# A change to a kernel

A Trainium2 kernel in raw Bass. Each change is traced through the code before it is run; then its result is given, and at the end why.

## The inputs

From the reference program:

~~~python
D_MODEL = 1024
BATCH = 1
SEQ = 1024
DEPTH = 1
GRID_W = 64
CTX_LEN = 256
HY_WIDTH = D_MODEL // 4
NA_HEAD_DIM = 64
NA_WIDTH = D_MODEL // 2
NA_HEADS = NA_WIDTH // NA_HEAD_DIM
LRU_WIDTH = D_MODEL // 4
LRU_BLOCKS = 4
MIX_WIDTH = HY_WIDTH + NA_WIDTH + LRU_WIDTH
IN_WIDTH = 3 * HY_WIDTH + 3 * NA_WIDTH + 2 * LRU_WIDTH
HY_ORDER = 2
HY_SHORT_CONV = 3
HY_BANDS = 16
HY_EMB = 2 * HY_BANDS + 1
HY_FILTER_HIDDEN = 64
HY_FAST_DECAY = 0.3
HY_SLOW_DECAY = 1.5
HY_DECAY_TARGET = 1e-2
NA_WIN_ROWS = 8
NA_WIN_COLS = 16
NA_COL_BLOCK = 16
NA_KEY_COLS = 32
LRU_CONV = 4
LRU_C = 8.0
D_FF = -(-8 * D_MODEL // (3 * 256)) * 256
RMS_EPS = 1e-6
NEG_INF = -1e30
kernel_name = 'hybrid_hyena_natten_rglru_diffusion_block'
~~~

The reference program's inputs, by name, type and shape:

~~~text
x: float32 [1, 1024, 1024]
c: float32 [1, 1024]
ctx: float32 [1, 256, 1024]
c_ctx: float32 [1024]
ada_w: float32 [1, 1024, 6144]
ada_b: float32 [1, 6144]
g_mix_pre: float32 [1, 1024]
g_mix_post: float32 [1, 1024]
g_ffn_pre: float32 [1, 1024]
g_ffn_post: float32 [1, 1024]
w_in: float32 [1, 1024, 2816]
w_out: float32 [1, 1024, 1024]
hy_conv_w: float32 [1, 3, 768]
hy_conv_b: float32 [1, 768]
hy_f_w1: float32 [1, 33, 64]
hy_f_b1: float32 [1, 64]
hy_f_w2: float32 [1, 64, 64]
hy_f_b2: float32 [1, 64]
hy_f_w3: float32 [1, 64, 1024]
hy_f_freq: float32 [1, 2, 64]
hy_bias: float32 [1, 2, 256]
na_rpb: float32 [1, 8, 15, 31]
lru_conv_w: float32 [1, 4, 256]
lru_conv_b: float32 [1, 256]
lru_wa: float32 [1, 2, 4, 64, 64]
lru_ba: float32 [1, 2, 256]
lru_wi: float32 [1, 2, 4, 64, 64]
lru_bi: float32 [1, 2, 256]
lru_lam: float32 [1, 2, 256]
ffn_w_gu: float32 [1, 1024, 5632]
ffn_w_down: float32 [1, 2816, 1024]
~~~

## The kernel

This version passes the check below. Parts that the changes do not touch are left out, as marked.

~~~python
import math
from contextlib import ExitStack
import numpy as np
import concourse.bass as bass
from concourse import mybir
F32 = mybir.dt.float32
F32R = mybir.dt.float32r
ALU = mybir.AluOpType
ACT = mybir.ActivationFunctionType
AX = mybir.AxisListType.X
ds = bass.ds
P = 128
D = 1024
SEQ = 1024
CTX = 256
KT = D // P
HALF = 512
GRID_W = 64
# ... lines 19 to 24 left out
FT = FF // P
ALL = CTX + SEQ
NEG = -1e30
EPS = 1e-6
# ... lines 29 to 31 left out
J_OUT, J_PRE = 0, 16
# ... lines 33 to 42 left out
TURNS = ((0, 2), (2, 6), (6, 10))
RESTS_POOL = ((0, 1, 2), (0, 1, 2), (0, 2))
# ... lines 45 to 51 stand in the diff
def lat_jobs():
    out = [(fi, *THIRDS[c]) for c in range(3) for fi in range(2)]
# ... lines 54 to 57 left out
FIRST = [min(j for j, job in enumerate(JOBS) if job[0] == fi) for fi in range(len(FEATS))]
LAST = [max(j for j, job in enumerate(JOBS) if job[0] == fi) for fi in range(len(FEATS))]
# ... lines 60 to 94 left out
    for rb, kind, _ in TABLES:
# ... lines 96 to 125 left out
    for kind, (rb, cols, local_first) in enumerate(TABLES):
# ... lines 127 to 129 left out
BLOCKS_Q = blocks()
# ... lines 131 to 135 left out
def program(nc, A, out):
    ctx = ExitStack()
    with ctx:
        base = 16512
        def at(name, off, shape, dt=F32):
            return nc.alloc_sbuf_tensor_at(name, [P] + list(shape), dt, offset=base + off)
        def sem(name):
            return ctx.enter_context(nc.semaphore(name))
        P_HY, P_Q, P_KV, P_XG, H_, S_, SM = 24576, 49152, 65536, 116736, 124928, 157696, 206848
        arena = nc.alloc_sbuf_tensor("arena", [P, 212832 // 4], F32)
        raw = at("raw", 0, [2, D])
        w_hi = at("w_hi", 8192, [2, D], F32R)
        w_lo = at("w_lo", 16384, [2, D], F32R)
# ... lines 149 to 183 left out
        dec = at("dec", S_ + 40960, [KT, HY])
        xin = [at(f"xin{r}", a, [D]) for r, a in enumerate((90112, 94208, 98304, 102400, 114688, 118784))]
        late_tiles = [at("late0", H_ + 30720, [2, ALL]), at("late1", H_ + 71680, [2, ALL])]
        def xin_all(n):
            return late_tiles[n - 8][:, :, 6 * P:10 * P] if n >= 8 else xin[n % 6][:].rearrange("p (a c) -> p a c", a=2)
# ... lines 189 to 195 stand in the diff
        l_i = [at("l_i0", P_KV + 5120, [ALL]), at("l_i1", V_ + 15360, [ALL])]
        l_a = [at("l_a0", P_KV + 10240, [ALL]), at("l_a1", P_Q, [ALL])]
# ... lines 198 to 202 left out
        fx = at("fx", P_HY, [90, HY])
# ... lines 204 to 214 left out
        tb = [at("tb0", S_ + 36864, [T_COLS]), at("tb1", V_, [T_COLS])]
        vtm = at("vtm", S_, [4, 18, P])
        ada1 = at("ada1x", V_ + 10752, [2, D])
        pr = at("pr", P_KV + 40960, [2, 2, 640])
        pT = at("pT", P_HY + 8192, [2, 2, 5, P])
        zpad = at("zpad", H_ + 26624, [BIAS_R * BIAS_C])
        x1h = [at("x1a", S_, [KT, HALF]), at("x1b", S_ + 16384, [KT, HALF])]
        yo = [at("yo0", H_, [KT, HALF]), at("yo1", P_KV + 16384, [KT, HALF])]
# ... lines 223 to 243 stand in the diff
        u1 = at("u1", S_ + 32768, [KT, HALF])
        sq1 = at("sq1", P_KV, [KT, HALF])
        T_OFF = (40960, 57344, 73728, 24576, 90112)
        t_hi = [at(f"t_hi{r}", a, [4, HALF], F32R) for r, a in enumerate(T_OFF)]
        t_lo = [at(f"t_lo{r}", a + 8192, [4, HALF], F32R) for r, a in enumerate(T_OFF)]
        tsum = at("tsum", 106496, [2, 4, HALF])
        st1 = at("st1", S_, [2, HALF])
        st2 = at("st2", S_ + 4096, [2, HALF])
        whi = [at(f"whi{r}", S_ + 8192 + 2048 * r if r < 4 else S_, [HALF], F32R) for r in range(NP)]
# ... lines 253 to 259 left out
        c22 = at("c22", S_ + 2048, [HALF])
        th0 = at("th0", H_ + 12288, [HALF])
        th1 = at("th1", H_ + 14336, [HALF])
        ab = [at("ab0", H_ + 16384, [HALF]), at("ab1", H_ + 18432, [HALF])]
        a0f = at("a0f", H_ + 20480, [2, HALF])
# ... lines 265 to 271 stand in the diff
            n = -(-n // 32) * 32
            t = at(name, so[0], shape)
# ... lines 274 to 276 left out
        ident = small("ident", [P])
        ones = small("ones", [P])
# ... lines 279 to 289 left out
        gffn = small("gffn", [KT])
        dsh = small("dsh", [4])
        ssq = small("ssq", [10])
        rx = small("rx", [10])
# ... lines 294 to 296 left out
        var4 = small("var4", [4])
        vcol = small("vcol", [4])
        rcol = small("rcol", [4])
        rstd4 = small("rstd4", [4])
# ... lines 301 to 303 left out
        ps = ctx.enter_context(nc.psum_tensor("ps", [P, 8, 512], F32))
        raw_ld = [sem("raw_ld0"), sem("raw_ld1")]
        hi_done, lo_done, job_done, acc_free = sem("hi_done"), sem("lo_done"), sem("job_done"), sem("acc_free")
# ... lines 307 to 325 left out
        achain = sem("achain")
        cols_ps, cols_ok = sem("cols_ps"), sem("cols_ok")
        silt_ok, sil_ok, silp_ok = sem("silt_ok"), sem("sil_ok"), sem("silp_ok")
        f_ps, f_arg, f_sin = sem("f_ps"), sem("f_arg"), sem("f_sin")
        k_ps, k_abs, k_eo, k_fix, kc_ok = [sem(n) for n in ("k_ps", "k_abs", "k_eo", "k_fix", "kc_ok")]
        amix_ok = sem("amix_ok")
        x_sq, x_rs, x_sqrt, x_n, x_tp, x_mod, x_hi, x_lo = [sem("x_" + n) for n in ("sq", "rs", "sqrt", "n", "tp", "mod", "hi", "lo")]
        lw_ld, l_conv, l_gp, l_gate, l_dve, l_act, l_done, lam_a, lam_d = [
            sem(n) for n in ("lw_ld", "l_conv", "l_gp", "l_gate", "l_dve", "l_act", "l_done", "lam_a", "lam_d")]
        c_ok, c_tp, c_ev, z_ok, z_tp, z_ev = [sem(n) for n in ("c_ok", "c_tp", "c_ev", "z_ok", "z_tp", "z_ev")]
        mask_ld, rz_ok, rz_ld, rp_ld, rs_ld, v_tp, v_ev, kl_ok, t_ok, qk_done, mx_ok, exp_ok, t_done, pt_a, pv_done, ot_free, modp, tz_ok = [
            sem(n) for n in ("mask_ld", "rz_ok", "rz_ld", "rp_ld", "rs_ld", "v_tp", "v_ev", "kl_ok", "t_ok", "qk_done",
                             "mx_ok", "exp_ok", "t_done", "pt_a", "pv_done", "ot_free", "modp", "tz_ok")]
        g_ld = [sem("g_ld0"), sem("g_ld1")]
# ... lines 340 to 349 stand in the diff
        pc_ld, PC_LD0 = g_ld, 256
        a_out, A_OUT0 = lraw_ld, 176
# ... lines 352 to 354 left out
        cg_out, CG_OUT0 = ada_ld, 256
        p1_ps, P1_PS0 = ljob, 54
        p1_ev, P1_EV0 = lhi, 22
# ... lines 358 to 362 left out
        x1_out, X1_OUT0 = par_ld, 272
        x1_ld, X1_LD0 = flt_ld, 32
# ... lines 365 to 368 left out
        m_ev, M_EV0 = c_ok, 6
        gate_ok, GATE_OK0 = c_ev, 6
        a_ok, A_OK0 = tz_ok, 2
        a0_hi, A0_HI0 = e_hi, 8
        a0_lo, A0_LO0 = e_lod, 3
        a1_hi, A1_HI0 = l_gate, 24
        a1_lo, A1_LO0 = x_lod, 8
        y0_ps, Y0_PS0 = i2_ps, 8
        y0_d, Y0_D0 = l_done, 4
        y0_a, Y0_A0 = l_act, 10
        p1_d = nc.dram_tensor("p1_d", (FT, P, HALF), F32, kind="Internal").ap()
# ... lines 380 to 387 stand in the diff
        w_gu = A["ffn_w_gu"][0].rearrange("(k p) n -> p k n", p=P)
        w_dn = A["ffn_w_down"][0].rearrange("(k p) n -> p k n", p=P)
# ... lines 390 to 405 left out
        HS = [slice(0, HALF), slice(HALF, SEQ)]
# ... lines 407 to 409 left out
        def lat_pieces(j):
# ... lines 411 to 424 left out
            row, end = max(a - CTX, 0) // GRID_W, (z - CTX) // GRID_W
            while row < end:
                g, r = row // 4, row % 4
                n = min(4 - r, end - row)
                x0 = CTX + row * GRID_W - a
# ... lines 430 to 436 stand in the diff
            bank = ps[:, 4 + g % 4, :]
            if g < 16:
# ... lines 439 to 454 left out
        def _(sp):
# ... lines 456 to 472 left out
            sp.dma_start(ones[:], A["ones"]).then_inc(par_ld, 16)
            def raw_dma(b, J, src, nk=KT, first=False):
                if not first:
                    sp.wait_ge(lo_done, J - 1)
                sp.dma_start(raw[:, b, 0:nk * P].rearrange("p (k n) -> p k n", n=P), src).then_inc(raw_ld[b], 16)
            def phase(J0, pairs, src, begin=1):
                with sp.Fori(begin, pairs) as i:
                    for b in range(2):
                        raw_dma(b, i * 2 + (J0 + b), src(i, b))
            def pair0(J0, src):
# ... lines 483 to 489 stand in the diff
                sp.dma_start(dst[:, q, :].rearrange("p (k n) -> p k n", n=P), src).then_inc(landed[q], 16)
            def lat_raw(fi):
# ... lines 492 to 494 left out
                sp.dma_start(raw[:, fi % 2, :].rearrange("p (k n) -> p k n", n=P), w_in[:, :, f * P:(f + 1) * P]).then_inc(lraw_ld[fi % 2], 16)
            sp.dma_start(hrow[0:1, :], A["hy_bias"].rearrange("a o c -> a (o c)")).then_inc(par_ld, 16)
            def k_raw(n):
                if n >= 2:
                    sp.wait_ge(klo, n - 1)
                sp.dma_start(raw[:, n % 2, :], A["ktab"][:, n * SEQ:(n + 1) * SEQ]).then_inc(kraw_ld[n % 2], 16)
# ... lines 501 to 566 left out
            def fft_filter(o):
                for j in range(RAD):
                    dst = kf1[:, j] if o else kf0[0][:, j] if j < 6 else kf0[1][:, j - 6]
# ... lines 570 to 615 left out
            for q in range(4):
                sp.dma_start(xr2[0][:, q, :], x_tok[q * P:(q + 1) * P, :]).then_inc(xr_ld, 16)
            phase(J_OUT, 4, src_o, 2)
            pair0(J_OUT + 8, src_o)
            sp.wait_ge(m_lo, 15)
            for q in range(4):
                sp.dma_start(xr2[1][:, q, :], x_tok[(4 + q) * P:(5 + q) * P, :]).then_inc(xr_ld, 16)
            phase(J_OUT + 8, 4, src_o)
            def gate_dma(f):
# ... lines 625 to 631 stand in the diff
            def cg_store(f):
                sp.wait_ge(c_eva, C_EVA0 + f + 1)
                sp.dma_start(cg_d[f], st2[:, f % 2, :]).then_inc(cg_out[f % 2], 16)
# ... lines 635 to 658 left out
            def act0_dma(i):
                if i >= 2:
                    sp.wait_ge(a0_lo, A0_LO0 + i - 1)
                sp.wait_ge(a_out[0], A_OUT0 + 16 * (i + 1))
                sp.dma_start(a0f[:, i % 2, :], act_d[0, i]).then_inc(a0_ld[i % 2], 16)
            def act1_dma(i):
                if i < 4:
                    sp.wait_ge(a_ok, A_OK0 + 2 * FT)
                else:
                    sp.wait_ge(a1_lo, A1_LO0 + i - 3)
                sp.wait_ge(a_out[1], A_OUT0 + 16 * (i + 1))
                sp.dma_start(a1f[:, i % 4, :], act_d[1, i]).then_inc(a1_ld[i % 4], 16)
            gate_dma(0)
            gate_dma(1)
            sp.wait_ge(n_x1, KT)
            sp.dma_start(x1_d, x1h[0][:].rearrange("p k n -> p (k n)")).then_inc(x1_out, 16)
            for f in range(FT):
                if f >= 2:
# ... lines 677 to 684 stand in the diff
            cg_store(FT - 2)
# ... lines 686 to 688 left out
            for u in range(FT):
                if 1 <= u < FT - 1:
                    first_dma(u + 1)
                if u + 2 < FT:
# ... lines 693 to 698 stand in the diff
                    act0_dma(2)
                act_store(u, 0)
# ... lines 701 to 730 stand in the diff
                act.wait_ge(raw_ld[b], half * 16 + 16)
                if not isinstance(J, int) or J >= 2:
                    act.wait_ge(job_done, J - 1)
                act.activation(w_hi[:, b, :], raw[:, b, :], ACT.Copy).then_inc(hi_done, 1)
# ... lines 735 to 737 left out
            def mean_square(n):
                place = SQUARES.index(n)
# ... lines 740 to 800 left out
            def head_of(J):
                split(J, J // 2, J % 2)
# ... lines 803 to 966 left out
            for g in VALUES_ACT:
                act.wait_ge(v_tp, g + 1)
                dst, src = value_tiles(g)
                act.activation(dst, src, ACT.Copy).then_inc(v_ev, 1)
            for n in range(33):
                if n < 32:
                    kind = BLOCKS_Q[n % 8][2]
                    L = BLOCKS_Q[n % 8][3] + CTX
                    for e in range(2):
# ... lines 976 to 978 left out
                        if n == e == 0:
                            act.wait_ge(z_tp, 1)
                            dst, src = mixed_channels(0)
# ... lines 982 to 1009 left out
            def root(N):
                act.wait_ge(n_var, N + 1)
                act.activation(vcol[:], vcol[:], ACT.Sqrt).then_inc(n_sqrt, 1)
# ... lines 1013 to 1016 left out
            def x1_squares(h, ks):
                dst = sq1 if h else x1sq
# ... lines 1019 to 1066 left out
            def gate_silu(u, h):
# ... lines 1068 to 1072 left out
                else:
                    act.wait_ge(m_ev, M_EV0 + 6 * u + 6)
# ... lines 1075 to 1077 left out
            def act0_head(i):
                act.wait_ge(a0_ld[i % 2], A0_LD0 + 16 * (i // 2 + 1))
                if i >= 2:
                    act.wait_ge(job_done, J_DN + i - 1)
                act.activation(a0h[:, i % 2, :], a0f[:, i % 2, :], ACT.Copy).then_inc(a0_hi, 1)
            def act1_head(i):
                act.wait_ge(a1_ld[i % 4], A1_LD0 + 16 * (i // 4 + 1))
# ... lines 1085 to 1094 stand in the diff
                if f == 8:
                    input_sums(0)
                if f >= 19:
                    for r in ((0, 1, 2), (3,), (4,))[f - 19]:
# ... lines 1099 to 1106 stand in the diff
                else:
                    act0_head(0)
                    act0_head(1)
                gate_silu(u, 1)
            for i in range(FT + 1):
                if 0 < i < FT:
                    head_of(J_DN + i + 1)
                    if i + 1 < FT:
# ... lines 1115 to 1154 stand in the diff
                pool.wait_ge(hi_done, i * 2 + (J0 + b + 1))
                pool.tensor_tensor(w_lo[:, b, :], raw[:, b, :], w_hi[:, b, :].bitcast(F32), ALU.subtract).then_inc(lo_done, 1)
            pool.memset(zpad[0:HEADS, :], 0.0).then_inc(rz_ok, 1)
            pool.memset(silp[:], 0.0).then_inc(silp_ok, 1)
            def rest_of(J):
                rest(0, J - J % 2, J % 2)
# ... lines 1161 to 1259 left out
            for f in range(FT):
                rest_of(J_PRE + f)
# ... lines 1262 to 1264 left out
            for u in range(FT):
                if u:
                    for r in range(NP):
# ... lines 1268 to 1275 stand in the diff
                def __init__(self):
                    self.n, self.i, self.per = 0, None, 0
                def __call__(self, ins):
                    ins.then_inc(dchain, 1)
                    self.n += 1
                    dve.wait_ge(dchain, self.n if self.i is None else self.i * self.per + self.n)
# ... lines 1282 to 1678 left out
            for g in VALUES_DVE:
                dve.wait_ge(v_tp, g + 1)
                dst, src = value_tiles(g)
# ... lines 1682 to 1684 left out
            for n in range(34):
                if n < 32:
# ... lines 1687 to 1691 left out
                    for e in range(2):
                        dve.wait_ge(t_ok, 12 * hp + 2 * kind + e + 1)
                        dve.tensor_tensor_reduce(out=pr[:, n % 2, e, 0:L + CTX], in0=s_flat(e, kind), in1=tb[e][:, at0:at0 + L + CTX],
                                                 scale=-1.0, scalar=3.0e38, op0=ALU.add, op1=ALU.min,
                                                 accum_out=amin[:, n % 2, e:e + 1]).then_inc(mx_ok, 1)
                    if n == 0:
                        dve.wait_ge(z_tp, 2)
                        dst, src = mixed_channels(1)
# ... lines 1700 to 1717 left out
            def add_square(v, k, acc, tmp):
                link(dve.tensor_tensor(acc[:] if k == 0 else tmp[:], v, v, ALU.mult))
                if k:
                    link(dve.tensor_tensor(acc[:], acc[:], tmp[:], ALU.add))
            def variance_of(N):
                dve.wait_ge(n_ps, N + 1)
                dve.tensor_scalar(vcol[:], ps[:, SUM_BANK[N], 0:4], 1.0 / D, EPS, ALU.mult, ALU.add).then_inc(n_var, 1)
            def inverse_root(N):
                dve.wait_ge(n_sqrt, N + 1)
                dve.reciprocal(rcol[:], vcol[:]).then_inc(n_rc, 1)
                dve.wait_ge(n_rb, N_RB0 + N + 1)
            def rstd_of(N):
                variance_of(N)
                inverse_root(N)
            def add_mixed(h, k):
                T = KT * h + k
                link(dve.scalar_tensor_tensor(a_f[:], yo[h][:, k, :], gmix[:, k:k + 1], rstd[2 * h], ALU.mult, ALU.mult))
# ... lines 1735 to 1741 stand in the diff
                    dve.wait_ge(n_sq, KT * h + k + 1)
                    link(dve.tensor_tensor(nrm[:], src[:, 0, :] if k == 1 else nrm[:], src[:, k, :], ALU.add))
            def ffn_input(k):
                dve.scalar_tensor_tensor(u0[:, k, :], x1h[0][:, k, :], affn[:, k:k + 1], rstd[1], ALU.mult, ALU.mult).then_inc(n_h, 1)
            def ffn_rest(k):
                dve.wait_ge(n_h, k + 1)
                dve.wait_ge(n_hh, k + 1)
                dve.scalar_tensor_tensor(hb_lo[:, k, :], u0[:, k, :], mod[:, 24 + k, 0:1], hb_hi[:, k, :].bitcast(F32),
                                         ALU.add, ALU.subtract).then_inc(n_hl, 1)
# ... lines 1751 to 1753 left out
            dve.nop().then_inc(n_sum, 1)
# ... lines 1755 to 1849 left out
            for u in range(FT):
# ... lines 1851 to 1877 left out
                dve.tensor_tensor(c12[:], x, ps[:, base + 2, :], ALU.add).then_inc(m_ev, 1)
# ... lines 1879 to 1882 left out
            for i in range(FT + 1):
                if i and i + 1 < FT:
                    dve.wait_ge(a0_hi, A0_HI0 + i + 2)
                    dve.tensor_tensor(a0l[:, (i + 1) % 2, :], a0f[:, (i + 1) % 2, :], a0h[:, (i + 1) % 2, :].bitcast(F32),
                                      ALU.subtract).then_inc(a0_lo, 1)
# ... lines 1888 to 1935 stand in the diff
                pe.wait_ge(hi_done, J + 1)
                for i_, k in enumerate(order or range(nk)):
                    if ready:
                        ready(k)
                    for n, x in enumerate(rhs(k)):
                        pe.matmul(dst, w_hi[:, b, k * P:(k + 1) * P], x, start=start and i_ == 0 and n == 0, stop=False)
                if between:
                    between()
                pe.wait_ge(lo_done, J + 1)
                for k in range(nk):
                    ins = pe.matmul(dst, w_lo[:, b, k * P:(k + 1) * P], rhs(k)[0], start=False, stop=stop and k == nk - 1)
                ins.then_inc(job_done, 1)
                return ins
# ... lines 1949 to 2087 left out
            def lat_job(j, between=None):
                fi, a, z = JOBS[j]
                b = fi % 2
                dst = ps[:, j % 2, 0:z - a]
# ... lines 2092 to 2178 left out
            def scores(n):
# ... lines 2180 to 2186 left out
                for i, (q_, k_) in enumerate(((qh[b], kh[b]), (qh[b], kl[b]), (ql[b], kh[b]))):
                    for part in range(2):
                        for e in range(2):
                            hh = slice(64 * e, 64 * e + 64)
                            if part == 0:
                                rhs = k_[hh, CTX + 256 * rb:CTX + 256 * rb + KROWS * GRID_W].rearrange("p (g k) -> p g k", g=3)[:, :, 4 * BLOCK_COLS[cb]:4 * (BLOCK_COLS[cb] + w)]
                                dst = ps[:, 2 * e, 512 - L:512] if local_first else ps[:, 2 * e + 1, 0:L]
                            else:
                                rhs = k_[hh, 0:CTX]
                                dst = ps[:, 2 * e + 1, 0:CTX] if local_first else ps[:, 2 * e, 512 - CTX:512]
# ... lines 2197 to 2224 left out
            def turn(u):
                b, kind = u % 2, BLOCKS_Q[u % 8][2]
# ... lines 2227 to 2276 left out
            def sum_over_features(N, acc):
                pe.wait_ge(n_sum, N + 1)
                for q in range(4):
                    ins = pe.matmul(ps[:, SUM_BANK[N], q:q + 1], acc[:, q * P:(q + 1) * P], ones[:, 0:1], start=True, stop=True)
                ins.then_inc(n_ps, 1)
            def spread_root(N):
                pe.wait_ge(n_rc, N_RC0 + N + 1)
                for q in range(4):
                    ins = pe.matmul(ps[:, ROOT_BANK[N], q * P:(q + 1) * P], rcol[:, q:q + 1].broadcast_to([P, P]), ident[:], start=True, stop=True)
                ins.then_inc(n_rb, 1)
# ... lines 2287 to 2325 left out
            def first_half(f, s):
                b, J, dst = f % 2, J_PRE + f, ps[:, 4 * s + f % 2, :]
# ... lines 2328 to 2357 left out
            def pair_product(u, r):
                dst = ps[:, 2 + 3 * (u % 2) + (0, 1, 2, 0, 2)[r], :]
# ... lines 2360 to 2363 left out
                if u == 1 and r == 0:
                    pe.wait_ge(c_eva, C_EVA0 + FT)
                    pe.wait_ge(n_var, 4)
                if r >= 3:
                    pe.wait_ge(m_ev, M_EV0 + 6 * u + (2 if r == 3 else 4))
                pe.wait_ge(wh_ok, WH_OK0 + NP * u + r + 1)
                for j in range(4):
                    if u == 0:
                        pe.wait_ge(tl_ok, TL_OK0 + NP * j + r + 1)
                    for x in (t_hi[r], t_lo[r]):
                        pe.matmul(dst, whi[r][:, j * P:(j + 1) * P], x[:, j, :], start=j == 0 and x is t_hi[r], stop=False)
                pe.wait_ge(wl_ok, WL_OK0 + NP * u + r + 1)
# ... lines 2376 to 2474 stand in the diff
        'lru_lam', 'ffn_w_gu', 'ffn_w_down']
def kernel(**inputs):
# ... lines 2477 to 2488 left out
~~~

## The check

Each version is built for the chip and then run in the instruction-level simulator with its race detector on. The run must end, and the outputs must be finite and agree with the reference within bounds. A version can fail by a data race, a semaphore race, a deadlock, NaN or inf, wrong values, a read of memory that it has not written, or a refusal by the build. The simulator fills memory that was never written with NaN and refuses most reads of bytes that still belong to an earlier tile. The race detector takes semaphore waits and drains, with what follows from them, as order. Queue order serves between TensorE's matmuls and transposes, except in the row-tile case below; on another engine it does not order a compute instruction's write after an earlier compute instruction's read, whatever the distance. It also counts as data races, when nothing orders them, two engines on one PSUM bank and 32-partition quadrant, reads included; two matmuls from different row tiles of one tiling mode into one bank and quadrant; and two Pool instructions in which different Q7 cores both read or both write the same 16 partitions, the cores being counted from each operand's start partition. A wait on an engine's compute instruction covers its earlier compute instructions. Most reads of SBUF or PSUM bytes last written under another tensor's name are refused, padding included.

## Change 1, to the kernel above

~~~diff
--- before.py
+++ after.py
@@ -45,7 +45,9 @@
 J_DN = J_PRE + FT
 J_D2 = J_DN + FT
 NP = 5
-M_LAST = (2, 3, 0, 1, 4, 5, 6, 7)
+LATE = 4
+TURN_UNIT = 3
+PIECES = (("a", 0), ("a", 1), ("b", 0), ("b", 1), ("b", 2), ("b", 3), ("a", 2), ("a", 3), ("g", 0))
 FEATS = (18, 19, 20, 21) + tuple(range(6)) + tuple(range(10, 18)) + tuple(range(6, 10))
 THIRDS = ((0, 448), (448, 896), (896, ALL))
 HALVES = ((CTX, CTX + HALF), (CTX + HALF, ALL))
@@ -189,7 +191,6 @@
         def xin_cols(n, k):
             return xin_all(n)[:, k // 4, (k % 4) * P:(k % 4 + 1) * P]
         xstat = [at(f"xstat{r}", a, [D]) for r, a in enumerate((S_ + 32768, S_ + 36864, H_ + 12288))]
-        xres = at("xres", S_ + 32768, [2, D])
         V_ = P_KV + 20480
         l_u = [at("l_u0", V_, [ALL]), at("l_u1", V_ + 5120, [ALL])]
         l_r = [at("l_r0", P_KV, [ALL]), at("l_r1", V_ + 10240, [ALL])]
@@ -223,21 +224,20 @@
         hm_hi = [at(f"hm_hi{k}", P_KV + 2048 * k, [HALF], F32R) for k in range(KT)]
         hm_lo = [at(f"hm_lo{k}", 81920 + 2048 * k if k < 2 else H_ + 14336 + 2048 * k, [HALF], F32R) for k in range(KT)]
         xr2 = [at("xr2", P_HY + 8192, [4, D]), at("xr3", P_HY + 24576, [4, D])]
-        yd = at("yd", S_ + 32768, [KT, HALF])
+        yd = at("yd", S_ + 32768, [4, D])
         hb3_hi = at("hb3_hi", S_ + 32768, [KT, HALF], F32R)
         hb3_lo = at("hb3_lo", P_KV + 32768, [KT, HALF], F32R)
         ysq = at("ysq", S_ + 16384, [HALF])
         yacc = at("yacc", S_ + 18432, [HALF])
         x1sq = at("x1sq", H_ + 16384, [KT, HALF])
-        ost = at("ost", S_ + 32768, [4, D])
-        x1t = at("x1t", H_, [4, D])
-        yta = at("yta", H_ + 16384, [4, HALF])
-        ydg = at("ydg", H_ + 24576, [2, HALF])
+        grow = at("grow", S_ + 4096, [D])
+        x1t0 = [at("x1t0", S_ + 8192, [2, D]), at("x1t1", H_ + 8192, [2, D])]
         a_hi = at("a_hi", P_HY, [FT, HALF], F32R)
         a_lo = at("a_lo", P_HY + 45056, [FT, HALF], F32R)
         F0 = P_HY + 90112
-        g_t = at("g_t", F0, [HALF])
-        sq = at("sq", F0, [2, HALF])
+        wl_hi = [at(f"wl_hi{n}", P_HY + 4096 * n, [D], F32R) for n in range(LATE)]
+        wl_lo = [at(f"wl_lo{n}", P_HY + 45056 + 4096 * n, [D], F32R) for n in range(LATE)]
+        sq = at("sq", F0, [D])
         a_f = at("a_f", F0 + 4096, [HALF])
         nrm = at("nrm", F0 + 8192, [HALF])
         u0 = at("u0", P_HY, [KT, HALF])
@@ -265,7 +265,6 @@
         a0h = at("a0h", H_ + 24576, [2, HALF], F32R)
         a0l = at("a0l", H_ + 28672, [2, HALF], F32R)
         a1f = at("a1f", H_, [4, HALF])
-        sqf = at("sqf", H_ + 28672, [HALF])
         so = [SM]
         def small(name, shape):
             n = 4 * int(np.prod(shape))
@@ -340,10 +339,11 @@
         rpad = nc.dram_tensor("rpad", (HEADS, BIAS_R, BIAS_C), F32, kind="Internal").ap()
         rskew = nc.dram_tensor("rskew", (HEADS, 16, BIAS_R, 32), F32, kind="Internal").ap()
         m_ld, n_sum, y_sq = sem("m_ld"), sem("n_sum"), sem("y_sq")
-        m_hi, m_lo, xr_ld, t_ev, n_sq, n_ps, n_var, n_sqrt, n_fin, n_tp, n_x1, n_h, n_hh, n_hl, t_tp, y_add = [
-            sem(n) for n in ("m_hi", "m_lo", "xr_ld", "t_ev", "n_sq", "n_ps", "n_var", "n_sqrt", "n_fin",
-                             "n_tp", "n_x1", "n_h", "n_hh", "n_hl", "t_tp", "y_add")]
-        dn_free = sem("dn_free")
+        m_hi, m_lo, xr_ld, t_ev, n_sq, n_ps, n_var, n_sqrt, n_tp, n_x1, n_h, n_hh, n_hl, t_tp = [
+            sem(n) for n in ("m_hi", "m_lo", "xr_ld", "t_ev", "n_sq", "n_ps", "n_var", "n_sqrt",
+                             "n_tp", "n_x1", "n_h", "n_hh", "n_hl", "t_tp")]
+        xp_ld = [sem("xp_ld0"), sem("xp_ld1")]
+        xt_out = [sem("xt_out0"), sem("xt_out1")]
         n_rc, N_RC0 = f1_ps, 8
         n_rb, N_RB0 = f1_cp, 8
         raw2_ld, RAW2_LD0 = kspec_ld, 128
@@ -380,8 +380,9 @@
         cg_d = nc.dram_tensor("cg_d", (FT, P, HALF), F32, kind="Internal").ap()
         act_d = nc.dram_tensor("act_d", (2, FT, P, HALF), F32, kind="Internal").ap()
         x1_d = nc.dram_tensor("x1_d", (P, KT * HALF), F32, kind="Internal").ap()
+        x1t_d = nc.dram_tensor("x1t_d", (4, P, D), F32, kind="Internal").ap()
         late_ld = [sem("late_ld0"), sem("late_ld1")]
-        o_tp, o_ev, st_out = sem("o_tp"), sem("o_ev"), [sem("st_out0"), sem("st_out1")]
+        o_ev, st_out = sem("o_ev"), [sem("st_out0"), sem("st_out1")]
         block = ctx.enter_context(nc.Block())
         w_in = A["w_in"][0].rearrange("(k p) n -> p k n", p=P)
         w_out = A["w_out"][0].rearrange("(k p) n -> p k n", p=P)
@@ -430,7 +431,7 @@
                 out.append((lat[:, g, r:r + n, :], src[:, x0:x0 + n * GRID_W].rearrange("p (r c) -> p r c", c=GRID_W), 1.0))
                 row += n
             return out
-        SUM_BANK, ROOT_BANK = (6, 7, 6, 6, 0), (7, 6, 6, 6, 1)
+        SUM_BANK, ROOT_BANK = (6, 7, 6, 6), (7, 6, 6, 6)
         def turn_bank(T):
             return 2 + T % 4 if T < KT else (2, 3, 7)[(T - KT) % 3]
         def value_tiles(g):
@@ -483,7 +484,6 @@
                 for b in range(2):
                     raw_dma(b, J0 + b, src(0, b), first=J0 == 0)
             src_o = lambda i, b: w_out[:, :, ds((i * 2 + b) * P, P)]
-            src_d = lambda j: w_dn[:, j % 3 * KT:min(j % 3 * KT + KT, FT), j // 3 * P:(j // 3 + 1) * P]
             def ada_dma(dst, q, n, src, landed):
                 if n is not None:
                     sp.wait_ge(mod_rd, n)
@@ -625,7 +625,18 @@
                 raw_dma(f % 2, J_PRE + f, w_gu[:, :, f * P:(f + 1) * P])
             def rows_dma(i):
                 sp.wait_ge(lo_done, J_DN + i - 1)
-                sp.dma_start(raw[:, i % 2, :], w_dn[:, i, :]).then_inc(raw_ld[i % 2], 16)
+                sp.dma_start(raw[:, i % 2, :], w_dn[:, i % FT, :]).then_inc(raw_ld[i % 2], 16)
+            def piece_dma(q):
+                if q < 2:
+                    sp.wait_ge(lo_done, J_DN)
+                    sp.wait_ge(x1_out, X1_OUT0 + 16)
+                else:
+                    sp.wait_ge(xt_out[q % 2], 16)
+                sp.dma_start(raw[:, q % 2, :].rearrange("p (k n) -> p k n", n=P),
+                             x1_d.rearrange("p (k n) -> p k n", n=HALF)[:, :, q * P:(q + 1) * P]).then_inc(xp_ld[q % 2], 16)
+            def piece_store(q):
+                sp.wait_ge(t_ev, PIECES.index(("a", q)) + 1)
+                sp.dma_start(x1t_d[q], raw[:, q % 2, :]).then_inc(xt_out[q % 2], 16)
             def p1_store(f):
                 sp.wait_ge(p1_ev, P1_EV0 + f + 1)
                 sp.dma_start(p1_d[f], st1[:, f % 2, :]).then_inc(p1_out[f % 2], 16)
@@ -677,8 +688,6 @@
                     cg_store(f - 2)
                 if f + 2 < FT:
                     gate_dma(f + 2)
-                else:
-                    rows_dma(f + 2 - FT)
                 p1_store(f)
                 if f in (16, 18):
                     pair_dma((f - 16) // 2)
@@ -693,6 +702,13 @@
                     pair_dma(u + 2)
                 if u:
                     act_store(u - 1, 1)
+                if u in (1, 2, 7, 8):
+                    piece_dma((1, 2, 7, 8).index(u))
+                if u in (5, 6, 11, 12):
+                    piece_store((5, 6, 11, 12).index(u))
+                if u in (17, 18):
+                    sp.wait_ge(xt_out[u - 17], 32)
+                    rows_dma(u - 17)
                 if u in (2, 3):
                     act0_dma(u - 2)
                 if u == FT - 1:
@@ -701,30 +717,26 @@
             act_store(FT - 1, 1)
             act1_dma(0)
             act1_dma(1)
-            sp.wait_ge(x1_out, X1_OUT0 + 16)
-            for i in range(FT):
-                if i + 2 < FT:
-                    rows_dma(i + 2)
-                    if i + 3 < FT:
-                        act0_dma(i + 3)
-                    act1_dma(i + 2)
-                else:
-                    raw_dma(i % 2, J_DN + i + 2, src_d(i + 2 - FT))
-                if 3 <= i < 3 + KT:
-                    c = (i - 3) * HALF
-                    sp.dma_start(x1h[0][:, i - 3, :], x1_d[:, c:c + HALF]).then_inc(x1_ld, 16)
             def outputs(q):
                 sp.wait_ge(o_ev, q + 1)
-                sp.dma_start(out[0, q * P:(q + 1) * P, :], xres[:, q % 2, :]).then_inc(st_out[q % 2], 16)
-            for j in range(2, 24):
-                raw_dma(j % 2, J_D2 + j, src_d(j), FT - 2 * KT if j % 3 == 2 else KT)
-                if j in (11, 14, 17, 20):
-                    outputs((j - 11) // 3)
+                sp.dma_start(out[0, q * P:(q + 1) * P, :], yd[:, q, :]).then_inc(st_out[q % 2], 16)
+            for i in range(2 * FT - 2):
+                rows_dma(i + 2)
+                if i + 3 < FT:
+                    act0_dma(i + 3)
+                if i + 2 < FT:
+                    act1_dma(i + 2)
+                if 3 <= i < 7:
+                    q = i - 3
+                    sp.dma_start(x1t0[q // 2][:, q % 2, :], x1t_d[q]).then_inc(x1_ld, 16)
+                if FT + 5 <= i < FT + 9:
+                    outputs(i - FT - 5)
             for q in range(4):
-                sp.wait_ge(o_ev, 5 + q)
-                sp.dma_start(out[0, (4 + q) * P:(5 + q) * P, :], ost[:, q, :]).then_inc(st_out[q % 2], 16)
+                for h in range(2):
+                    sp.wait_ge(o_ev, 5 + 2 * q + h)
+                    sp.dma_start(out[0, (4 + q) * P:(5 + q) * P, HS[h]], yd[:, q, HS[h]]).then_inc(st_out[h], 16)
             for b in range(2):
-                sp.wait_ge(st_out[b], 64)
+                sp.wait_ge(st_out[b], 96)
         @block.scalar
         def _(act):
             def split(J, half, b):
@@ -1085,10 +1097,23 @@
                 if i == 0:
                     act.wait_ge(prod, PROD0 + NP * FT)
                 act.activation(a_hi[:, i, :], a1f[:, i % 4, :], ACT.Copy).then_inc(a1_hi, 1)
+            def turned(n):
+                kind, q = PIECES[n]
+                src = ps[:, 0:2, :].rearrange("p a b -> p (a b)")
+                act.wait_ge(t_tp, n + 1)
+                if kind == "a":
+                    act.activation(raw[:, q % 2, :], src, ACT.Copy).then_inc(t_ev, 1)
+                elif kind == "b":
+                    act.activation(x1h[1][:, :, q * P:(q + 1) * P], src.rearrange("p (k n) -> p k n", n=P), ACT.Copy).then_inc(t_ev, 1)
+                else:
+                    for r in range(2):
+                        act.wait_ge(cg_out[r], CG_OUT0 + 16 * FT // 2)
+                    act.activation(grow[:], src, ACT.Copy).then_inc(t_ev, 1)
             chain = {2: lambda: root(2), 3: lambda: x1_squares(1, range(4)), 4: lambda: x1_squares(1, range(4, 8)),
                      6: lambda: root(3), 9: lambda: input_sums(1), 11: lambda: input_sums(2), 13: lambda: input_sums(3)}
             for f in range(FT):
-                head_of(J_PRE + f + 1)
+                if f + 1 < FT:
+                    head_of(J_PRE + f + 1)
                 if f in chain:
                     chain[f]()
                 first_copy(f)
@@ -1099,8 +1124,10 @@
                         pair_head(0, r)
             for u in range(FT):
                 gate_silu(u, 0)
-                if u == 0:
-                    head_of(J_DN + 1)
+                if 0 <= u - TURN_UNIT < len(PIECES):
+                    turned(u - TURN_UNIT)
+                if u >= FT - 2:
+                    head_of(J_DN + u - (FT - 2))
                 if u + 1 < FT:
                     for r in range(NP):
                         pair_head(u + 1, r)
@@ -1115,40 +1142,41 @@
                         act0_head(i + 1)
                 if i:
                     act1_head(i - 1)
-            for n, m in enumerate(M_LAST[1::2]):
-                if n < 3:
-                    act.wait_ge(y0_ps, Y0_PS0 + 2 * n + 2)
+            for q in (1, 3):
+                act.wait_ge(y0_ps, Y0_PS0 + q + 1)
+                act.activation(yd[:, q, :], ps[:, 2 * q:2 * q + 2, :].rearrange("p a b -> p (a b)"), ACT.Copy).then_inc(y0_a, 1)
+            def row_squares(q):
+                if q % 2 == 0:
+                    act.wait_ge(y0_d, Y0_D0 + q // 2 + 1)
                 else:
-                    act.wait_ge(job_done, J_DN + FT)
-                act.activation(yd[:, m, :], ps[:, m, :], ACT.Copy).then_inc(y0_a, 1)
-            def x1_columns(q):
-                act.wait_ge(t_tp, q + 1)
-                act.activation(x1t[:, q, :], ps[:, 4 + 2 * (q % 2):6 + 2 * (q % 2), :].rearrange("p a b -> p (a b)"), ACT.Copy).then_inc(t_ev, 1)
-            def down_out(k):
-                act.wait_ge(job_done, J_D2 + 3 * k + 3)
-                if k >= 3:
-                    act.wait_ge(y_add, k - 2)
-                act.activation(sq[:, k % 2, :] if k else sqf[:], ps[:, 2 + k % 2, :], ACT.Square).then_inc(y_sq, 1)
-                if k >= 2:
-                    act.wait_ge(t_tp, 4 + k - 1)
-                act.activation(ydg[:, k % 2, :], ps[:, 2 + k % 2, :], ACT.Copy, scale=gffn[:, k:k + 1]).then_inc(dn_free, 1)
+                    act.wait_ge(y0_a, Y0_A0 + q // 2 + 1)
+                if q:
+                    act.wait_ge(y_sq, q)
+                act.activation(sq[:], yd[:, q, :], ACT.Square, accum_out=ssq[:, q:q + 1]).then_inc(y_sq, 1)
+            def late_head(i):
+                J, n = J_DN + i, i - (2 * FT - LATE)
+                act.wait_ge(raw_ld[J % 2], 16 * (J // 2) + 16)
+                act.wait_ge(job_done, J_D2 + 2 * n + 2)
+                act.activation(wl_hi[n][:], raw[:, J % 2, :], ACT.Copy).then_inc(hi_done, 1)
             act.activation(arec[:, 0, :], ones[:, 0:2], ACT.Sqrt)
-            act.wait_ge(a1_lo, A1_LO0 + FT)
-            for j in range(23):
-                head_of(J_D2 + j + 1)
-                if j == 0:
-                    x1_columns(0)
-                    x1_columns(1)
-                if j % 3 == 0 and j:
-                    down_out(j // 3 - 1)
+            for j in range(1, FT - LATE):
+                head_of(J_D2 + j)
+                if j in (1, 2):
+                    row_squares(2 * j - 2)
+                    row_squares(2 * j - 1)
                 if j == 3:
-                    x1_columns(2)
-                    x1_columns(3)
-                if j == 4:
-                    root(4)
-            down_out(7)
-            act.wait_ge(n_var, 6)
-            act.activation(var4[:], var4[:], ACT.Sqrt).then_inc(n_sqrt, 1)
+                    act.wait_ge(n_var, 5)
+                    act.activation(var4[:], var4[:], ACT.Sqrt).then_inc(n_sqrt, 1)
+            for i in range(2 * FT - LATE, 2 * FT):
+                late_head(i)
+            for q in range(4):
+                for h in range(2):
+                    c = 2 * q + h
+                    act.wait_ge(y0_ps, Y0_PS0 + 4 + c + 1)
+                    act.wait_ge(y_sq, 4 + c)
+                    act.activation(sq[:, HS[h]], ps[:, c, :], ACT.Square, accum_out=rx[:, c:c + 1]).then_inc(y_sq, 1)
+                act.wait_ge(n_var, 6 + q)
+                act.activation(vcol[:, q:q + 1], vcol[:, q:q + 1], ACT.Sqrt).then_inc(n_sqrt, 1)
         @block.gpsimd
         def _(pool):
             def rest(i, J0, b):
@@ -1268,8 +1296,12 @@
                         pair_rest(u, r)
             rest_of(J_DN)
             rest_of(J_DN + 1)
-            for j in range(2, FT + 24):
+            for j in range(2, 2 * FT - LATE):
                 rest_of(J_DN + j)
+            for n in range(LATE):
+                J = J_DN + 2 * FT - LATE + n
+                pool.wait_ge(hi_done, J + 1)
+                pool.tensor_tensor(wl_lo[n][:], raw[:, J % 2, :], wl_hi[n][:].bitcast(F32), ALU.subtract).then_inc(lo_done, 1)
         @block.vector
         def _(dve):
             class Chain:
@@ -1735,7 +1767,7 @@
                 dve.wait_ge(n_tp, T + 1)
                 dve.tensor_tensor(x1h[h][:, k, :], a_f[:], ps[:, turn_bank(T), :], ALU.add).then_inc(n_x1, 1)
                 dve.wait_ge(n_x1, T + 1)
-            rstd = [ps[:, ROOT_BANK[N], :] for N in range(5)]
+            rstd = [ps[:, ROOT_BANK[N], :] for N in range(4)]
             def square_sums(h, ks):
                 src = sq1 if h else x1sq
                 for k in ks:
@@ -1888,48 +1920,33 @@
                 if i:
                     dve.wait_ge(a1_hi, A1_HI0 + i)
                     dve.tensor_tensor(a_lo[:, i - 1, :], a1f[:, (i - 1) % 4, :], a_hi[:, i - 1, :].bitcast(F32), ALU.subtract).then_inc(a1_lo, 1)
-            for n, m in enumerate(M_LAST[0::2]):
-                dve.wait_ge(y0_ps, Y0_PS0 + 2 * n + 1)
-                dve.tensor_scalar(yd[:, m, :], ps[:, m, :], 1.0, None, ALU.mult).then_inc(y0_d, 1)
-            dve.wait_ge(y0_a, Y0_A0 + 4)
-            dve.wait_ge(y0_d, Y0_D0 + 4)
-            for k in range(KT):
-                add_square(yd[:, k, :], k, nrm, a_f)
-            dve.nop().then_inc(n_sum, 1)
-            variance_of(4)
-            inverse_root(4)
-            dve.wait_ge(x1_ld, X1_LD0 + 16 * KT)
-            for k in range(KT):
-                link(dve.scalar_tensor_tensor(a_f[:], yd[:, k, :], gffn[:, k:k + 1], rstd[4], ALU.mult, ALU.mult))
-                link(dve.tensor_tensor(x1h[0][:, k, :], a_f[:], x1h[0][:, k, :], ALU.add))
-            dve.nop().then_inc(n_fin, 1)
-            for k in range(1, KT - 1):
-                dve.wait_ge(y_sq, k + 1)
-                link(dve.tensor_tensor(nrm[:], sqf[:] if k == 1 else nrm[:], sq[:, k % 2, :], ALU.add))
-                dve.nop().then_inc(y_add, 1)
-                if k == 4:
-                    dve.wait_ge(t_tp, 8)
-                    for q in range(4):
-                        dve.tensor_copy(yta[:, q, :], ps[:, 4 + q, :]).then_inc(t_ev, 1)
-                if k < 5:
-                    q = k - 1
-                    dve.wait_ge(o_tp, q + 1)
-                    if q >= 2:
-                        dve.wait_ge(st_out[q % 2], 16)
-                    dve.tensor_copy(xres[:, q % 2, :], ps[:, 0:2, :].rearrange("p a b -> p (a b)")).then_inc(o_ev, 1)
-            dve.nop().then_inc(n_sum, 1)
-            dve.wait_ge(n_ps, 6)
-            dve.tensor_scalar(var4[:].rearrange("p (c b) -> p b c", b=2), ps[:, 0:2, 0:2], 1.0 / D, EPS, ALU.mult, ALU.add).then_inc(n_var, 1)
+            for q in (0, 2):
+                dve.wait_ge(y0_ps, Y0_PS0 + q + 1)
+                dve.tensor_copy(yd[:, q, :], ps[:, 2 * q:2 * q + 2, :].rearrange("p a b -> p (a b)")).then_inc(y0_d, 1)
+            dve.wait_ge(y_sq, 4)
+            dve.tensor_scalar(var4[:], ssq[:, 0:4], 1.0 / D, EPS, ALU.mult, ALU.add).then_inc(n_var, 1)
+            dve.wait_ge(n_sqrt, 5)
+            link(dve.reciprocal(rstd4[:], var4[:]))
+            dve.wait_ge(x1_ld, X1_LD0 + 64)
+            dve.wait_ge(t_ev, len(PIECES))
+            for q in range(4):
+                link(dve.scalar_tensor_tensor(yd[:, q, :], yd[:, q, :], rstd4[:, q:q + 1], grow[:], ALU.mult, ALU.mult))
+                dve.tensor_tensor(yd[:, q, :], yd[:, q, :], x1t0[q // 2][:, q % 2, :], ALU.add).then_inc(o_ev, 1)
             for b in range(2):
                 dve.wait_ge(st_out[b], 32)
-            dve.wait_ge(t_ev, 8)
-            dve.wait_ge(n_sqrt, 6)
-            link(dve.reciprocal(rstd4[:], var4[:]))
-            dve.wait_ge(t_tp, 4 + KT)
             for q in range(4):
-                dve.scalar_tensor_tensor(ost[:, q, 0:HALF], yta[:, q, :], rstd4[:, q:q + 1], x1t[:, q, 0:HALF], ALU.mult, ALU.add)
-                dve.scalar_tensor_tensor(ost[:, q, HALF:D], ps[:, 4 + q, :], rstd4[:, q:q + 1], x1t[:, q, HALF:D],
-                                         ALU.mult, ALU.add).then_inc(o_ev, 1)
+                for h in range(2):
+                    dve.wait_ge(y0_ps, Y0_PS0 + 4 + 2 * q + h + 1)
+                    link(dve.tensor_tensor(yd[:, q, HS[h]], ps[:, 2 * q + h, :], grow[:, HS[h]], ALU.mult))
+                dve.wait_ge(y_sq, 4 + 2 * q + 2)
+                link(dve.tensor_tensor(vcol[:, q:q + 1], rx[:, 2 * q:2 * q + 1], rx[:, 2 * q + 1:2 * q + 2], ALU.add))
+                dve.tensor_scalar(vcol[:, q:q + 1], vcol[:, q:q + 1], 1.0 / D, EPS, ALU.mult, ALU.add).then_inc(n_var, 1)
+                dve.wait_ge(n_sqrt, 6 + q)
+                link(dve.reciprocal(rcol[:, q:q + 1], vcol[:, q:q + 1]))
+                for h in range(2):
+                    y = yd[:, q, HS[h]].rearrange("p (k n) -> p k n", n=P)
+                    dve.scalar_tensor_tensor(y, y, rcol[:, q:q + 1], x1h[1][:, 4 * h:4 * h + 4, q * P:(q + 1) * P],
+                                             ALU.mult, ALU.add).then_inc(o_ev, 1)
         @block.tensor
         def _(pe):
             def product(J, b, dst, rhs, nk=KT, start=True, stop=True, between=None, ready=None, order=None):
@@ -2376,99 +2393,96 @@
                 for j in range(4):
                     ins = pe.matmul(dst, wlo[r][:, j * P:(j + 1) * P], t_hi[r][:, j, :], start=False, stop=j == 3)
                 ins.then_inc(prod, 1)
+            def turn_residual(n):
+                kind, q = PIECES[n]
+                if n:
+                    pe.wait_ge(t_ev, n)
+                else:
+                    pe.wait_ge(p1_ev, P1_EV0 + FT)
+                    pe.wait_ge(n_x1, 2 * KT)
+                if kind == "a":
+                    pe.wait_ge(xp_ld[q % 2], 16 * (q // 2 + 1))
+                for k in range(KT):
+                    dst = ps[:, k // 4, (k % 4) * P:(k % 4 + 1) * P]
+                    if kind == "g":
+                        ins = pe.matmul(dst, gffn[:, k:k + 1].broadcast_to([P, P]), ident[:], start=True, stop=True)
+                    else:
+                        src = raw[:, q % 2, k * P:(k + 1) * P] if kind == "a" else x1h[1][:, k, q * P:(q + 1) * P]
+                        ins = pe.transpose(dst, src, ident[:])
+                ins.then_inc(t_tp, 1)
             for u in range(FT):
+                if 0 <= u - TURN_UNIT < len(PIECES):
+                    turn_residual(u - TURN_UNIT)
                 for r in range(NP):
                     pair_product(u, r)
-            for i in range(FT):
-                J, b = J_DN + i, i % 2
-                pe.wait_ge(hi_done, J + 1)
-                pe.wait_ge(a0_lo, A0_LO0 + i + 1)
-                def head(m):
-                    if i == 0 and m == 0:
-                        pe.wait_ge(p1_ev, P1_EV0 + FT)
-                    if i == 0 and m == 2:
-                        pe.wait_ge(m_ev, M_EV0 + 6 * (FT - 1))
-                    if i == 0 and m == 5:
-                        pe.wait_ge(m_ev, M_EV0 + 6 * FT)
-                    for x in (a0h, a0l):
-                        pe.matmul(ps[:, m, :], w_hi[:, b, m * P:(m + 1) * P], x[:, b, :], start=i == 0 and x is a0h, stop=False)
-                def tail(m):
-                    return pe.matmul(ps[:, m, :], w_lo[:, b, m * P:(m + 1) * P], a0h[:, b, :], start=False, stop=i == FT - 1)
-                if i < FT - 1:
-                    for m in range(KT):
-                        head(m)
-                    pe.wait_ge(lo_done, J + 1)
-                    for m in range(KT):
-                        ins = tail(m)
+            def bank_free(i, c):
+                if i == 0 and c == 0:
+                    pe.wait_ge(t_ev, len(PIECES))
+                if i == 0 and c == 2:
+                    pe.wait_ge(m_ev, M_EV0 + 6 * (FT - 1))
+                if i == 0 and c == 5:
+                    pe.wait_ge(m_ev, M_EV0 + 6 * FT)
+                if i == FT and c % 4 == 0:
+                    pe.wait_ge(y0_d, Y0_D0 + c // 4 + 1)
+                if i == FT and c % 4 == 2:
+                    pe.wait_ge(y0_a, Y0_A0 + c // 4 + 1)
+            def tokens(i, x, q):
+                qs = slice(q * P, (q + 1) * P)
+                return (a0h, a0l)[x][:, i % 2, qs] if i < FT else (a_hi, a_lo)[x][:, i - FT, qs]
+            def weights(i, x):
+                n = i - (2 * FT - LATE)
+                return (wl_hi, wl_lo)[x][n][:] if n >= 0 else (w_hi, w_lo)[x][:, i % 2, :]
+            def row_product(i, c, ax, wx):
+                if ax == 0 and wx == 0:
+                    bank_free(i, c)
+                return pe.matmul(ps[:, c, :], tokens(i, ax, c // 2), weights(i, wx)[:, HS[c % 2]],
+                                 start=i % FT == 0 and ax == 0 and wx == 0, stop=i % FT == FT - 1 and wx == 1)
+            def row_ready(i):
+                pe.wait_ge(hi_done, J_DN + i + 1)
+                if i < FT:
+                    pe.wait_ge(a0_hi, A0_HI0 + i + 1)
                 else:
-                    pe.wait_ge(lo_done, J + 1)
-                    for m in M_LAST:
-                        head(m)
-                        ins = tail(m)
-                        if m != M_LAST[-1]:
-                            ins.then_inc(y0_ps, 1)
+                    pe.wait_ge(a1_hi, A1_HI0 + i - FT + 1)
+            def rest_ready(i):
+                if i < FT:
+                    pe.wait_ge(a0_lo, A0_LO0 + i + 1)
+                else:
+                    pe.wait_ge(a1_lo, A1_LO0 + i - FT + 1)
+            def row(i):
+                row_ready(i)
+                for c in range(8):
+                    row_product(i, c, 0, 0)
+                rest_ready(i)
+                for c in range(8):
+                    row_product(i, c, 1, 0)
+                pe.wait_ge(lo_done, J_DN + i + 1)
+                for c in range(8):
+                    ins = row_product(i, c, 0, 1)
                 ins.then_inc(job_done, 1)
-            def output_turns(q):
-                for k in range(KT):
-                    ins = pe.transpose(ps[:, k // 4, (k % 4) * P:(k % 4 + 1) * P],
-                                       x1h[0][:, k, q * P:(q + 1) * P], ident[:])
-                ins.then_inc(o_tp, 1)
-            def down_job(k, c):
-                nk = KT if c < 2 else FT - 2 * KT
-                if c == 0:
-                    if k < 2:
-                        pe.wait_ge(y0_a if k else y0_d, (Y0_A0 if k else Y0_D0) + 1)
-                    else:
-                        pe.wait_ge(dn_free, k - 1)
-                if k == 0:
-                    pe.wait_ge(a1_lo, A1_LO0 + c * KT + nk)
-                product(J_D2 + 3 * k + c, (3 * k + c) % 2, ps[:, 2 + k % 2, :],
-                        lambda i: (a_hi[:, c * KT + i, :], a_lo[:, c * KT + i, :]), nk, start=c == 0, stop=c == 2)
-            def x1_columns(q):
-                for k in range(KT):
-                    ins = pe.transpose(ps[:, 4 + 2 * (q % 2) + k // 4, (k % 4) * P:(k % 4 + 1) * P],
-                                       x1h[1][:, k, q * P:(q + 1) * P], ident[:])
-                ins.then_inc(t_tp, 1)
-            def down_columns(k):
-                pe.wait_ge(dn_free, k + 1)
-                for q in range(4):
-                    ins = pe.transpose(ps[:, 4 + q, (k % 4) * P:(k % 4 + 1) * P], ydg[:, k % 2, q * P:(q + 1) * P], ident[:])
-                ins.then_inc(t_tp, 1)
-            for k in range(KT):
-                for c in range(3):
-                    down_job(k, c)
-                    if k == 0 and c == 0:
-                        pe.wait_ge(y0_a, Y0_A0 + 4)
-                        pe.wait_ge(y0_d, Y0_D0 + 4)
-                        x1_columns(0)
-                        x1_columns(1)
-                    if k == 1 and c == 0:
-                        sum_over_features(4, nrm)
-                    if k == 1 and c == 1:
-                        spread_root(4)
-                if k == 0:
-                    pe.wait_ge(t_ev, 2)
-                    x1_columns(2)
-                    x1_columns(3)
-                else:
-                    pe.wait_ge(t_ev, 4 if k < 5 else 8)
-                    down_columns(k - 1)
-                if k == 2:
-                    pe.wait_ge(n_fin, 1)
-                if 2 <= k < 6:
-                    if k > 2:
-                        pe.wait_ge(o_ev, k - 2)
-                    output_turns(k - 2)
-            pe.wait_ge(n_sum, 6)
-            for half in range(2):
-                for last in range(2):
-                    if last and half == 0:
-                        pe.wait_ge(y_sq, KT)
-                    for q in (2 * half, 2 * half + 1):
-                        src = sq[:, (KT - 1) % 2, q * P:(q + 1) * P] if last else nrm[:, q * P:(q + 1) * P]
-                        ins = pe.matmul(ps[:, q % 2, q // 2:q // 2 + 1], src, ones[:, 0:1], start=not last, stop=last == 1)
-            ins.then_inc(n_ps, 1)
-            down_columns(KT - 1)
+            for i in range(FT - 1):
+                row(i)
+            row_ready(FT - 1)
+            rest_ready(FT - 1)
+            pe.wait_ge(lo_done, J_DN + FT)
+            for q in range(4):
+                for c in (2 * q, 2 * q + 1):
+                    for ax, wx in ((0, 0), (1, 0), (0, 1)):
+                        ins = row_product(FT - 1, c, ax, wx)
+                ins.then_inc(y0_ps, 1)
+            pe.nop().then_inc(job_done, 1)
+            for i in range(FT, 2 * FT - LATE):
+                row(i)
+            for c in range(8):
+                for i in range(2 * FT - LATE, 2 * FT):
+                    if c == 0:
+                        row_ready(i)
+                        rest_ready(i)
+                    for ax in range(2):
+                        row_product(i, c, ax, 0)
+                    if c == 0:
+                        pe.wait_ge(lo_done, J_DN + i + 1)
+                    ins = row_product(i, c, 0, 1)
+                ins.then_inc(y0_ps, 1)
 _INS = ['x', 'c', 'ctx', 'c_ctx', 'ada_w', 'ada_b', 'g_mix_pre', 'g_mix_post', 'g_ffn_pre', 'g_ffn_post',
         'w_in', 'w_out', 'hy_conv_w', 'hy_conv_b', 'hy_f_w1', 'hy_f_b1', 'hy_f_w2', 'hy_f_b2', 'hy_f_w3',
         'hy_f_freq', 'hy_bias', 'na_rpb', 'lru_conv_w', 'lru_conv_b', 'lru_wa', 'lru_ba', 'lru_wi', 'lru_bi',
~~~

### Trace

1. Hunks in order.
- Constants: `M_LAST` goes; `LATE`, `TURN_UNIT`, `PIECES` (9 entries) come.
- SBUF: `xres`, `ost`, `x1t`, `yta`, `ydg`, `g_t`, `sqf` go. `yd` becomes [4, D], `sq` [D]. New: `grow`, `x1t0`, `wl_hi`, `wl_lo`.
- Semaphores: `xp_ld`, `xt_out` added; `n_fin`, `y_add`, `dn_free`, `o_tp` removed. DRAM `x1t_d` added; banks for N=4 removed.
- SP: `rows_dma` uses `i % FT`; `piece_dma` and `piece_store` go through `raw`; `rows_dma(0/1)` move to u=17, 18; new tail and output stores.
- ACT: `turned`, `row_squares`, `late_head`; `head_of(J_DN)` and `head_of(J_DN+1)` move to u=20, 21.
- Pool: `rest_of` up to 2·FT−LATE, then `wl_lo`.
- DVE: token-major epilogue.
- PE: `turn_residual`, `row`, new `y0_ps` and `job_done` increments.

2. Numbers. D_FF is 2816, so FT=22, J_DN=38, J_D2=60. Row i is job J=38+i; after it `job_done` should be 39+i.

3. `piece_dma` waits for `lo_done >= J_DN`. Gate jobs are 16..37 and rest J raises `lo_done` to J+1, so 38 means every gate rest has read `raw`. A rest waits `hi_done`, so the ACT heads are covered too. The wait on `x1_out` orders the read of `x1_d`. Slots: q=0 at u=1, q=1 at u=2, stores at u=5, 6; q=2 at u=7 waits `xt_out[0] >= 16`, the store of q=0. Stores q=2, 3 at u=11, 12 bring each `xt_out` to 32, which `rows_dma(0/1)` waits for. Each of these semaphores has one DMA in flight at a time. Slot reuse closes.

4. Turns. PE piece n at u=3+n waits `t_ev >= n`; ACT waits `t_tp >= n+1`, so banks 0 and 1 alternate strictly. `pair_product` uses banks 2..7. For kind "a", ACT overwrites `raw` after the transposes that read it, covered by `t_tp`. Store waits: ("a",0)→1, ("a",1)→2, ("a",2)→7 (u=9), ("a",3)→8 (u=10), all earlier than the SP unit that waits. PE u=3 needs only SP u=1; PE u=9 needs SP u=7. No cycle appears. For kind "b" the in-place write touches only column block q, just read. Piece 0 waits `p1_ev` for the first halves; whether `first_half(f, 1)` (banks 4, 5) or another reader touches banks 0, 1 later is in omitted lines.

5. `grow` at S_+4096, 4096 bytes, is `st2`. ACT waits both `cg_out` at CG_OUT0+176, all 11 stores each. `x1t0[0]` at S_+8192..16384 covers `whi0..3`; `x1t0[1]` at H_+8192..16384 covers `th0`, `th1`. The load at SP i=3 follows `rows_dma(5)`, waiting `lo_done >= 42`, so rest 41, head 41, `job_done >= 40`, row 1, whose predecessor waited `m_ev` at 6·FT. It also follows `act1_dma`, which waited `a_ok` for all units. `xt_out` at 32 orders the `x1t_d` reads. Closed.

6. Heads and rests. ACT head 38 at u=20 needs `rows_dma(0)` from SP u=17. Pool's `rest_of(38)` follows all its pair rests, which need ACT pair heads up to u=21, issued at u=20 after head 38; nothing there needs rest 38. Heads 39..59 follow; `head_of(J_D2)` depends on the omitted condition at lines 1111 to 1114, where i=21 gives J_DN+22=60. The new loop gives 61..77, `late_head` 78..81. `raw_ld` for J=78 is 16·39+16, the count `split` would use.

7. `pe.nop().then_inc(job_done, 1)` after row 21. The Trainium skill, "PSUM — Partial Sum Buffer", states that a nop increment can fire while earlier matmuls are still in flight and is not a completion signal. Who waits on `job_done >= 60`? `head_of(61)`: `act.wait_ge(job_done, J - 1)`, then writes `w_hi[:, 1, :]`, which row 21 (21 % 2 = 1) reads. In ACT's order, before that head stands `for q in (1, 3): act.wait_ge(y0_ps, Y0_PS0 + q + 1)`; q=3 waits the increment on the last matmul of row 21, which covers all earlier ones. The `w_hi` write is ordered without the nop. Pool's rest 61 writes `w_lo[:, 1]` after `hi_done >= 62`, which follows. DVE's `n_sum` nop increments follow `link` waits; this nop has none.

8. Can the early nop confuse a lower wait? Row 20 raises `job_done` to 59 on its last matmul; head 60 waits `job_done >= 59` at i=21 and writes `w_hi[:, 0]`, read by row 20. If the nop fired before row 20 completed, 59 would be met by the wrong increment. Between them PE waits `hi_done >= 60` (head 59, needing only `job_done >= 58`), `a0_hi` for row 21 (`act0_head(21)` waits `job_done >= 38+20 = 58`), `a0_lo`, and `lo_done >= 60`. None of these follows row 20's increment. So nothing orders the nop, a sequencer instruction, after the completion of row 20's last matmul, except dispatch of the 24 matmuls of row 21. The same page says the sequencer waits only for dispatch, and TensorE's queue is 64 deep. The wait `job_done >= 59` can thus be met by the nop's increment: a wait that two increments can meet, unguarded by any `y0_ps` wait, since those come later on ACT.

9. Late weights. `wl_hi[n]` overlays `a_hi` rows 2n, 2n+1; `late_head` waits `job_done >= 62+2n`, rows 22..23+2n done. `wl_lo[n]` overlays the matching `a_lo` rows, via `hi_done`. Late rows read `a_hi[18..21]`, beyond byte 16384. Closed.

10. PSUM after row 21. DVE copies banks 0-1 and 4-5, ACT 2-3 and 6-7, while PE's row 21 writes only higher banks. Row 22: c=0 waits `y0_d` 1, c=2 `y0_a` 1, c=4 `y0_d` 2, c=6 `y0_a` 2. Each `start=True` owns a whole bank.

11. Final epilogue. After `y0_ps >= Y0_PS0+4+c+1`, ACT runs `activation(sq[:, HS[h]], ps[:, c, :], ACT.Square…)` and DVE runs `tensor_tensor(yd[:, q, HS[h]], ps[:, 2 * q + h, :], grow…)`. For c=0 both wait on the same value, Y0_PS0+5, and both read bank 0 on all 128 partitions. ACT's other wait is `y_sq >= 4+c`, its own. DVE waits `y_sq >= 4 + 2q + 2` only after both its PSUM reads. ACT waits `n_var >= 6+q` only after its reads. Neither read precedes the other for any c. Two engines on one bank and quadrant, reads included, is a data race under the check; the same skill page records ScalarE-read with VectorE-read as a collision.

12. Remaining places. `o_ev` counts 4+8, waits 5..12. `st_out`: 32 each from the first four stores, then 64 more, 96. DVE waits 32 before rewriting `yd`. `yd` in-place writes follow `y_sq >= 4`. `ssq` and `rx` have 10 columns. The `n_var` values 5..9 and `n_sqrt` 5..9 match. The second DVE op per q increments `o_ev`, and the next touches another q.

13. Weighing. Step 8 comes earlier, but it needs the nop to overtake a matmul dispatched 24 instructions before, so it is possible rather than certain. Step 11 is unordered on every schedule: ACT and DVE both read bank 0 after `y0_ps` reaches Y0_PS0+5. The forecast is a PSUM bank data race in the final epilogue, with a semaphore race on `job_done` as the second candidate.

Verdict before the run: it fails with a data race (chance of passing: 5 in 100).

### Result

The version failed with a semaphore race.

~~~text
SemaphoreRace: PE (I-13901) increments semaphore 104:job_done from 59 to 60 and is not ordered after Activation (I-3193)'s wait for it >= 59, which can be met by PE (I-13872) (incremented it to 59) and also by this update: on hardware the wait may pass after either.
~~~

## Trying a fix

Step 8: PE I-13901 is the nop, raising `job_done` 59 to 60; I-13872 is row 20's last matmul; I-3193 is head 60's wait. The nop can be made to follow that matmul's completion, which waiting for `y0_ps` supplies. Step 11's shared bank read is mended too.

~~~diff
--- before.py
+++ after.py
@@ -1937,5 +1937,5 @@
             for q in range(4):
                 for h in range(2):
-                    dve.wait_ge(y0_ps, Y0_PS0 + 4 + 2 * q + h + 1)
+                    dve.wait_ge(y_sq, 4 + 2 * q + h + 1)
                     link(dve.tensor_tensor(yd[:, q, HS[h]], ps[:, 2 * q + h, :], grow[:, HS[h]], ALU.mult))
                 dve.wait_ge(y_sq, 4 + 2 * q + 2)
@@ -2470,4 +2470,5 @@
                         ins = row_product(FT - 1, c, ax, wx)
                 ins.then_inc(y0_ps, 1)
+            pe.wait_ge(y0_ps, Y0_PS0 + 4)
             pe.nop().then_inc(job_done, 1)
             for i in range(FT, 2 * FT - LATE):
~~~

The fourth `y0_ps` increment sits on row 21's last matmul, so the nop now follows row 20's increment as well, and no count changes. In the epilogue `y_sq` 5 + c follows ACT's square of bank c, so DVE reads after it; ACT needs DVE's `n_var` only after both squares, so no cycle forms. The remaining risk is a race in left-out lines, such as tiles sharing bytes with `x1t0`, that the first report hid. Chance of passing: 80 in 100.

The patched version passed the check.

The pass confirms both hunks together; neither was run alone, nor was the patched version run on a chip. The patch cures the fault but orders more than needed: PE waits out row 21 before row 22. Before the change the `job_done` increment sat on row 21's last matmul and needed no such wait. That matmul now carries the fourth `y0_ps` increment, so putting `job_done` there in its place would change ACT's `y0_ps` waits too.

## Why change 1 failed

An increment that a wait did not count is safe when it is ordered after the wait or after the increments that the wait counted. Before the change the last `tail(m)` matmul carried the increment to 60, and TensorE's matmuls complete in program order, so 60 implied 59. The change put it on a `pe.nop()` that is ordered neither after head 60's wait for 59 nor after row 20's last matmul, so that wait can also be met by the nop.

By the Trainium skill, "PSUM — Partial Sum Buffer", a chip may be exposed too: `w_hi` could be overwritten while row 20 reads it (not run).

The trace in hindsight. Step 8 found the real cause. Step 13 went wrong in ranking it: "it needs the nop to overtake a matmul dispatched 24 instructions before, so it is possible rather than certain." That assumed that the detector reports a semaphore race only when the overtaking happens in time. The check takes order from waits, drains and queue order between TensorE's matmuls and transposes, row tiles apart, and step 8 had already shown that no wait ties the nop to row 20's completion. The missing order was as certain as the bank conflict of step 11. It arises at row 21, before the epilogue after row 43, so it should have ranked first.

Step 6 is also false in calling the condition on `head_of(J_D2)` omitted. It is printed as `if 0 < i < FT:` above `head_of(J_DN + i + 1)`, and gives head 60 at i = 21.

Step 11's conflict was not reported by any run. The patched version removes it by letting DVE wait on `y_sq` before each bank read.

To carry over. When a change moves an increment of a counted semaphore from an engine instruction onto a trailing nop, check the waits for lower values as well as for the new one. It is enough that the increment is ordered after each wait for a lower value or after the increments that the wait counted. Where it is ordered after neither, the check can report it whether or not the overtaking happens in the run, so rank it by where it stands in the program.
